# A change to a kernel

A Trainium2 kernel in raw Bass. Each change is traced through the code before it is run; then its result is given, and at the end why.

## The inputs

From the reference program:

~~~python
D_MODEL = 2048
BATCH = 1
SEQ = 256
DEPTH = 2
CHUNK = 64
QBLOCK = 128
N_A_LAYERS = DEPTH // 2
N_B_LAYERS = DEPTH - N_A_LAYERS
EXPAND = 2
W_A = EXPAND * D_MODEL
POOL_WINDOWS = (2, 4, 8, 16)
N_POOL_GROUPS = len(POOL_WINDOWS)
G_A = W_A // N_POOL_GROUPS
N_HEADS = 16
QK_NOPE = 128
QK_ROPE = 64
QK_HEAD = QK_NOPE + QK_ROPE
V_HEAD = 128
KV_LORA = 512
Q_LORA = 512
W_B = N_HEADS * V_HEAD
ROPE_THETA = 10000.0
EPS = 1e-6
DEPTH_2 = 1
HEAD_DIM = 64
A_HEADS = 16
A_KV_HEADS = 2
WINDOW = 128
BLOCK = 128
B_HEADS = 16
KV_RANK = 256
IDX_HEADS = 16
IDX_DIM = 64
TOPK_MAX = 256
NUM_BUCKETS = 32
MAX_DISTANCE = 128
D_FF = 5632
CONV_WIDTH = 3
NEG_INF = -1e30
IDX_SCALE = IDX_DIM ** -0.5 * IDX_HEADS ** -0.5
MIX_WIDTH = (A_HEADS + B_HEADS) * HEAD_DIM
A_Q = A_HEADS * HEAD_DIM
A_KV = A_KV_HEADS * HEAD_DIM
B_Q = B_HEADS * HEAD_DIM
I_Q = IDX_HEADS * IDX_DIM
IN_WIDTH = A_Q + 2 * A_KV + B_Q + KV_RANK + I_Q + IDX_DIM + IDX_HEADS
_drawn_inputs = setup_inputs
def setup_inputs(seed=0):
    out = dict(first_inputs(seed))
    for name, value in second_inputs(seed + 1).items():
        if name != "x":
            out[name + "_2"] = value
    return out
def setup_inputs(seed=0):
    import zlib
    import numpy as np
    out = dict(_drawn_inputs(seed))
    spreads = {}
    factors = {'a_norm_g': 3.294,
     'a_scale': 4.562,
     'kv_norm_g': 8.0,
     'kv_latent_g': 8.0,
     'k_norm_g': 8.0,
     'b_norm_g': 8.0,
     'b_q_latent_g': 8.0,
     'b_q_norm_g': 8.0,
     'norm_attn_2': 17.196,
     'attn_sinks_2': 64.0,
     'kv_norm_2': 64.0,
     'norm_ffn_2': 33.792,
     'conv_b_2': 62.104,
     'norm_final_2': 7.812,
     'b_mod_2': 3.54,
     'rel_bias_2': 8.0}
    for name, (base, spread) in spreads.items():
        noise = np.random.default_rng([zlib.crc32(name.encode()), seed]).standard_normal(out[name].shape)
        drawn = base * np.exp(spread * noise) if base else spread * noise
        out[name] = __import__('jax').numpy.asarray(drawn.astype(out[name].dtype))
    for name, factor in factors.items():
        out[name] = (out[name] * factor).astype(out[name].dtype)
    return out
~~~

## The kernel

This version passes the check below. Parts that the changes do not touch are left out, as marked.

~~~python
from contextlib import ExitStack
import numpy as np
import concourse.bass as bass
from concourse import mybir
F32 = mybir.dt.float32
F32R = mybir.dt.float32r
I32 = mybir.dt.int32
ALU = mybir.AluOpType
ACT = mybir.ActivationFunctionType
AX = mybir.AxisListType
P = 128
TOK = 256
HALVES = TOK // P
D = 2048
KD = D // P
# ... lines 16 to 18 left out
GROUPS = len(POOL_WINDOWS)
# ... lines 20 to 22 left out
HEADS = 16
NOPE, ROPE, VD, LORA = 128, 64, 128, 512
QK = NOPE + ROPE
CHUNK = 64
PAIRS = HEADS // 2
# ... lines 28 to 33 left out
DFF = 5632
KF = DFF // P
FBLOCKS = DFF // 512
# ... lines 37 to 42 left out
RING = 4
AHEAD = 3
SLAB_K = 2
SLAB_N = 512
SLAB = SLAB_K * SLAB_N
SC = P + TOK
V_A_NORM, V_A_SCALE, V_KV_NORM, V_KV_LAT, V_B_NORM, V_Q_LAT = 0, 16, 48, 64, 68, 84
V_NORM_ATTN, V_C, V_KV_NORM2, V_KN, V_QN, V_KR, V_QR, V_KRS, V_QRS = 88, 104, 120, 122, 123, 124, 125, 126, 127
V_BMOD, V_NORM_FFN, V_NORM_FIN, V_CONV, V_CONVB = 128, 224, 240, 256, 256 + 3 * KF
V_ROWS = V_CONVB + KF
# ... lines 53 to 57 left out
def constants():
# ... lines 59 to 82 left out
    cols, at = {}, 0
# ... lines 84 to 87 left out
SB_END = 229344
LOW, MOD_AT, W_AT, MID, H_AT, FAR = 16512, 73824, 82048, 114816, 148288, 181056
MOD_RING = 3
# ... lines 91 to 100 stand in the diff
    def step(self, n=1):
        self.k += n
    def value(self, add=0):
        return self.k + add
    def total(self):
        return self.k
    def slot(self, ring):
        return self.k % ring
    def turn(self, ring, add=0):
        return self.k // ring + add
def two_block_kernel(nc, t, out, cols):
    fixed = ExitStack()
    with fixed:
        def home(start, end):
            at = [start]
            def sb(name, shape, dt=F32):
                tile = nc.alloc_sbuf_tensor_at(name, shape, dt, offset=at[0])
                at[0] += -(-4 * int(np.prod(shape[1:])) // 32) * 32
                assert at[0] <= end, (name, at[0], end)
                return tile
            return sb
        def sem(name):
            return fixed.enter_context(nc.semaphore(name))
        low = home(LOW, MOD_AT)
        xT = low("xT", [P, KD, TOK])
        raw = [low(f"raw{s}", [P, SLAB]) for s in range(RING)]
        tmp = [low(f"tmp{s}", [P, 4, TOK]) for s in range(2)]
        table = low("table", [P, t["consts"].shape[1]])
        vec = low("vec", [P, V_ROWS])
        ones = low("ones", [P, TOK])
        eps = low("eps", [P, 1])
        rms_std = low("rms_std", [P, TOK])
        rms_inv = low("rms_inv", [P, TOK])
        mod = low("mod", [P, 6, KD])
        gain1 = low("gain1", [P, KD])
        gain2 = low("gain2", [P, KD])
# ... lines 137 to 143 left out
        x_ms = low("x_ms", [P, HALVES])
        x_inv = low("x_inv", [P, HALVES])
# ... lines 146 to 151 left out
        h_hi = h_sb("h_hi", [P, KD, TOK], F32R)
        h_lo = h_sb("h_lo", [P, KD, TOK], F32R)
# ... lines 154 to 158 left out
        acc = [fixed.enter_context(nc.psum_tensor(f"acc{s}", [P, 4, TOK], F32)) for s in range(2)]
        sums = fixed.enter_context(nc.psum_tensor("sums", [P, 2, 512], F32))
        side = fixed.enter_context(nc.psum_tensor("side", [P, 2, 512], F32))
        rms_sum, lat_sum = sums[:, 0, 0:TOK], sums[:, 1, 0:TOK]
        acc_banks = [a[:, :, :].rearrange("p (b j) t -> p b (j t)", b=2) for a in acc]
        bias_lines = nc.dram_tensor("bias_lines", [2 * HEADS, P, SC], F32)
        pos = home(MOD_RAW_AT - 1024, MOD_RAW_AT)("pos", [P, TOK], I32)
        mid = home(MID, H_AT)
        x_tok = mid("x_tok", [P, HALVES, D])
        rows = [mid(f"vec_rows{s}", [P, P]) for s in range(4)]
        mid, far = home(MID, H_AT), home(FAR, MOD_RAW_AT - 1024)
# ... lines 170 to 176 left out
        hk_hi = home(FAR, FAR + 16384)("hk_hi", [P, KD, TOK], F32R)
        hk_lo = home(MID, MID + 16384)("hk_lo", [P, KD, TOK], F32R)
        mid = home(MID, H_AT)
        gate_b = mid("gate_b", [P, HEADS, TOK])
        kq = [mid(f"kq{s}", [P, 4, TOK]) for s in range(2)]
# ... lines 182 to 187 stand in the diff
        qr_swap = mid("qr_swap", [P, TOK])
        qr_sq = mid("qr_sq", [P, TOK])
        m_root = mid("m_root", [P, 8])
# ... lines 191 to 208 left out
        mid = home(MID, H_AT)
# ... lines 210 to 214 left out
        bias = far("bias", [P, HEADS, TOK])
# ... lines 216 to 233 left out
        prob = [late(f"prob{s}", [P, 2, SC]) for s in range(AHEAD)]
        mid, far = home(MID, H_AT), home(FAR, SB_END)
# ... lines 236 to 242 stand in the diff
        hi_ready = sem("hi_ready")
        lo_ready = sem("lo_ready")
        slab_used = sem("slab_used")
        acc_taken = [sem(f"acc_taken{s}") for s in range(2)]
        ident_in, table_in, vec_in, rel_in, pos_in, bias_in, bias_out, sinks_in = map(sem, (
            "ident_in", "table_in", "vec_in", "rel_in", "pos_in", "bias_in", "bias_out", "sinks_in"))
        rope_rows_in = sem("rope_rows_in")
        x_in = [sem(f"x_in{m}") for m in range(4)]
        const_set, x_turned, vec_turned, vec_ready, line_sum, line_ready = map(sem, (
# ... lines 252 to 257 stand in the diff
        y_hi_ready, y_lo_ready = map(sem, ("y_hi_ready", "y_lo_ready"))
        csilu_ready, mod_summed, mod_ready = map(sem, ("csilu_ready", "mod_summed", "mod_ready"))
        mod_landed = [sem(f"mod_landed{s}") for s in range(MOD_RING)]
        lat_sq, lat_stat, lat_std, lat_norm, lat_hi_ready, lat_lo_ready = map(sem, (
            "lat_sq", "lat_stat", "lat_std", "lat_norm", "lat_hi_ready", "lat_lo_ready"))
        angle_ready, trig_ready, kr_ready, kr_done = map(sem, ("angle_ready", "trig_ready", "kr_ready", "kr_done"))
        m_ksq, m_sq, m_swapped, m_folded, gate_ready, m_stat, m_std, m_recip, m_diag_ready, m_spread, m_kinv_ready, m_qk, m_score, m_max_ready, m_exp, m_prob_ready, \
            m_turned, m_turned_in, m_pv, m_out_ready, m_mix_hi, mix_lo = map(sem, (
                "m_ksq", "m_sq", "m_swapped", "m_folded", "gate_ready", "m_stat", "m_std", "m_recip", "m_diag_ready", "m_spread", "m_kinv_ready", "m_qk", "m_score", "m_max_ready",
                "m_exp", "m_prob_ready", "m_turned", "m_turned_in", "m_pv", "m_out_ready", "m_mix_hi", "mix_lo"))
        side_done, side_taken, bias_ready = map(sem, ("side_done", "side_taken", "bias_ready"))
        idx_dots, idx_relu, idx_added = map(sem, ("idx_dots", "idx_relu", "idx_added"))
        att = []
        for kind in ("win", "sel"):
# ... lines 272 to 280 stand in the diff
            w = tile[:, 0:SLAB_K * 2 * QK].rearrange("p (k n) -> p k n", k=SLAB_K)
# ... lines 282 to 291 left out
        def _(sp):
# ... lines 293 to 375 left out
            def ff_down(i):
                for m in range(4):
                    stream(down, SLAB_N, i * SLAB_N, m * SLAB_N)
            ff_up(0)
            for i in range(FBLOCKS // 2):
                for a in range(2):
                    ff_up(i * 2 + (a + 1))
                    ff_down(i * 2 + a)
# ... lines 384 to 393 stand in the diff
                for rep in range(2):
                    gp.dma_start(rows[0][row:row + 1, rep * ROPE:(rep + 1) * ROPE], g[NOPE:QK].unsqueeze(0)).then_inc(rope_rows_in, 16)
                    for half in range(2):
                        lo = rep * ROPE + half * (ROPE // 2)
# ... lines 398 to 405 left out
            loads = Count()
            for v in range(6):
                for j in range(MOD_TILES):
                    slot = loads.slot(MOD_RING)
                    if loads.total() >= MOD_RING:
                        gp.wait_ge(mod_used, loads.value(1 - MOD_RING))
# ... lines 412 to 417 stand in the diff
                                 tab(kind).unsqueeze(1).broadcast_to([P, HEADS, TOK]), ALU.add).then_inc(bias_ready, 1)
            def scale(kind):
                for p in range(TILES):
                    gp.wait_ge(att[kind]["inv"], p + 1)
                    pr, inv = prob[p % AHEAD], a_inv[p % AHEAD]
# ... lines 423 to 431 left out
        def _(act):
            slabs, done, macros, groups, lats = (Count() for _ in range(5))
            def split(n):
                for _ in range(n):
                    s = slabs.slot(RING)
                    act.wait_ge(raw_landed[s], slabs.turn(RING, 1) * 16)
                    act.wait_ge(slab_used, slabs.value(1))
                    act.activation(w_hi[s][:, :], raw[s][:, :], ACT.Copy).then_inc(hi_ready, 1)
                    slabs.step()
# ... lines 441 to 462 left out
            for r, at, n, v in vec_src:
# ... lines 464 to 498 stand in the diff
                act.wait_ge(x_in[m], 16)
                for half in range(HALVES):
# ... lines 501 to 512 left out
            def split_to(n):
                split(n - slabs.total())
# ... lines 515 to 542 left out
            at = GROUP_AT[GROUPS]
            split_to(at + 1)
# ... lines 545 to 551 stand in the diff
                act.wait_ge(acc_taken[macros.slot(2)], macros.turn(2, 2))
                macros.step()
            def latent(a, b):
                after_taken()
                act.activation(b[:, :, :], a[:, :, :], ACT.Square).then_inc(lat_sq, 1)
                lats.step()
            def latent_split(a, hi, k):
                act.wait_ge(lat_stat, lats.value())
                act.activation(rms_std[:, :], lat_sum, ACT.Sqrt, bias=eps[:, :], scale=1.0 / (k * P)).then_inc(lat_std, 1)
                act.wait_ge(lat_norm, lats.value())
                act.activation(hi[:, :, :], a[:, 0:k, :], ACT.Copy).then_inc(lat_hi_ready, 1)
            def swap_halves(o, x):
                for n in range(2):
                    to, x0 = n * ROPE, x[n]
# ... lines 566 to 579 stand in the diff
            latent(kq[0], kq[1])
# ... lines 581 to 600 left out
            def bias_store(n):
                h = slice(n * HEADS // 2, (n + 1) * HEADS // 2)
                act.dma_start(bias_lines[h, :, :], lines[h, :].unsqueeze(1).broadcast_to([HEADS // 2, P, SC])).then_inc(bias_out, 16)
# ... lines 604 to 661 left out
            for i in range(PAIRS // 2 - 1):
                for a in range(2):
# ... lines 664 to 669 left out
                    m_hi(i * 2 + a)
# ... lines 671 to 677 stand in the diff
            m_hi(PAIRS - 2)
# ... lines 679 to 681 left out
            m_turn_in()
# ... lines 683 to 704 stand in the diff
            split(4)
            latent_split(tmp[1], lat_hi, 2)
# ... lines 707 to 751 left out
            split(16)
# ... lines 753 to 763 stand in the diff
                macros.step()
                act.activation(conv_silu[:, :, :], conv[:, :, :], ACT.Silu).then_inc(conv_silu_ready, 1)
            def ff_g(a):
# ... lines 767 to 792 stand in the diff
            dve.sem_inc(lo_ready, RING)
            for s in acc_taken:
# ... lines 795 to 797 left out
            def link(ins):
                steps.step()
                ins.then_inc(dve_step, 1)
                dve.wait_ge(dve_step, steps.value())
# ... lines 802 to 816 left out
            def split(n):
                for _ in range(n):
                    s = slabs.slot(RING)
                    dve.wait_ge(hi_ready, slabs.value(1))
                    dve.tensor_tensor(w_lo[s][:, :], raw[s][:, :], f32(w_hi[s][:, :]), ALU.subtract).then_inc(lo_ready, 1)
                    slabs.step()
                    mod_tiles()
# ... lines 824 to 839 left out
            def col(c, n=1, rows=P):
                return vec[0:rows, c:c + n]
# ... lines 842 to 853 left out
                last = dve.tensor_scalar(rms_std[:, half * P:(half + 1) * P], tab("ident"), x_inv[:, half:half + 1], None, ALU.mult)
            last.then_inc(x_diag, 1)
            def norm_root():
# ... lines 857 to 868 stand in the diff
                        if inv is not None:
                            last = dve.scalar_tensor_tensor(part(j)[:, n, :], xT[:, c, :], gain(c), inv, ALU.mult, ALU.mult)
                        else:
# ... lines 872 to 879 stand in the diff
                    else:
                        for n in range(2):
# ... lines 882 to 900 stand in the diff
                s = product(n_slabs)
                if scale is None:
                    taken(dve.tensor_tensor(xT[:, bass.ds(m, 4), :], acc[s][:, :, :], xT[:, bass.ds(m, 4), :], ALU.add))
                else:
                    for n in range(4):
                        x = flat(xT[:, bass.ds(m + n, 1), :])
                        last = dve.scalar_tensor_tensor(x, acc[s][:, n, :], mod[:, scale, bass.ds(m + n, 1)], x, ALU.mult, ALU.add)
                    taken(last)
            mods = Count()
            def take_mod(v):
                mods.step()
                dve.wait_ge(mod_summed, mods.value())
                m = flat(mod[:, bass.ds(v, 1), :])
                dve.tensor_tensor(m, side[:, 1, 0:KD], vec[:, bass.ds(v * KD + V_BMOD, KD)], ALU.add).then_inc(mod_ready, 1)
# ... lines 915 to 917 left out
            def split_to(n):
                split(n - slabs.total())
# ... lines 920 to 964 left out
            for g in range(GROUPS):
# ... lines 966 to 974 left out
                if g:
                    for m in range(4):
                        split_to(at + 24 + 4 * m)
                        add_product(4, 4 * m)
# ... lines 979 to 993 stand in the diff
                lats.step()
# ... lines 995 to 1038 left out
            for m in range(4):
# ... lines 1040 to 1042 left out
                if m == 1:
                    rope_angles()
# ... lines 1045 to 1057 stand in the diff
                dve.wait_ge(m_swapped, pairs.value())
                s = product(2)
# ... lines 1060 to 1113 left out
            for i in range(PAIRS // 2 - 1):
                for a in range(2):
# ... lines 1116 to 1120 left out
                    m_gate(i * 2 + a)
                    m_soft()
# ... lines 1123 to 1128 stand in the diff
            m_low(PAIRS - 2)
            m_soft()
            m_scale()
            split(3)
            dve.wait_ge(mix_lo, PAIRS - 1)
# ... lines 1134 to 1150 stand in the diff
                macros.step(2)
            split(4)
# ... lines 1153 to 1193 left out
                    dve.tensor_tensor(h_lo[:, c, :], sums[:, p % 2, 0:TOK], f32(h_hi[:, c, :]), ALU.subtract).then_inc(sm["mix_lo"], 1)
# ... lines 1195 to 1244 left out
            link(dve.tensor_scalar(sel[:, :], sel[:, :], -1.0, -NEG, ALU.add, ALU.mult))
            for m in range(1, 4):
# ... lines 1247 to 1266 stand in the diff
                link(last)
# ... lines 1268 to 1307 stand in the diff
            pe.sem_inc(slab_used, RING)
            pe.sem_inc(m_pv, 2)
            ident = tab("ident")
            def mm(o, lhsT, rhs, start=False, stop=False):
                return pe.matmul(o, lhsT, rhs, start=start, stop=stop, skip_group_check=True)
            def w_slot(k, n):
                s = slabs.slot(RING)
                hi = w_hi[s][:, 0:k * n].rearrange("p (k n) -> p k n", k=k)
# ... lines 1316 to 1323 left out
            def gemm(n_slabs, x_hi, x_lo, tiles, k=SLAB_K, n=SLAB_N, before=None, x0=0):
                a = acc[set_free()]
                for s in range(n_slabs):
                    hi, lo = w_slot(k, n)
                    if before:
                        before(s)
                    for i, (c0, rows) in enumerate(tiles):
                        o = a[0:rows, i, :]
                        for kk in range(k):
                            x = s * k + kk + x0
                            first = s == 0 and kk == 0 and i % 2 == 0
                            end = s == n_slabs - 1 and kk == k - 1 and (i % 2 == 1 or i == len(tiles) - 1)
                            mm(o, hi[:, kk, c0:c0 + rows], x_hi[:, x, :], start=first)
                            mm(o, hi[:, kk, c0:c0 + rows], x_lo[:, x, :])
                            last = mm(o, lo[:, kk, c0:c0 + rows], x_hi[:, x, :], stop=end)
                    last.then_inc(slab_used, 1)
                    slabs.step()
            four = [(i * P, P) for i in range(4)]
            def sum_squares(k_tiles, o, x, first, end):
# ... lines 1343 to 1353 stand in the diff
                return before
# ... lines 1355 to 1373 left out
            def mod_sum():
                mods.step()
                pe.wait_ge(mod_used, mods.value() * MOD_TILES)
                if mods.total() > 1:
                    pe.wait_ge(mod_ready, mods.value())
                for n in range(KD):
                    last = mm(side[:, 1, n:n + 1], mod_acc[:, n * P:(n + 1) * P], ones[:, 0:1], start=n == 0, stop=n == KD - 1)
                last.then_inc(mod_summed, 1)
# ... lines 1382 to 1394 left out
            for g in range(GROUPS):
# ... lines 1396 to 1401 left out
                for m in range(2):
                    gemm(4, pool_hi, pool_lo, four, before=pooled)
# ... lines 1404 to 1410 stand in the diff
                pe.wait_ge(lat_sq, lats.value())
                sum_squares(k, lat_sum, x, True, True).then_inc(lat_stat, 1)
# ... lines 1413 to 1419 left out
            pe.wait_ge(mod_ready, 4)
            mm(side[0:2 * HEADS, 1, 0:SC], rel[:, :], tab("onehot", rows=BUCKETS), start=True, stop=True).then_inc(line_sum, 1)
# ... lines 1422 to 1435 stand in the diff
                    hi, lo = w_slot(2, 512)
# ... lines 1437 to 1486 left out
            def m_output(slot):
                pe.wait_ge(m_turned_in, heads.value())
                for e in range(2):
                    d = slice(e * VD, (e + 1) * VD)
                    last = weigh(sums[:, 0, e * TOK:(e + 1) * TOK], vs[slot][:, 0, d], vs[slot][:, 1, d], m_probT[:, e, :], e == 0, e == 1)
# ... lines 1492 to 1497 stand in the diff
                        o = side[:, e, lo:lo + n]
                        mm(o, kq[slot][:, 2 + e, tok], kq[slot][:, e, 0:n], start=half == 0)
# ... lines 1500 to 1528 left out
            def last_pair(s):
                if s == 0:
                    pe.wait_ge(mix_lo, PAIRS - 1)
# ... lines 1532 to 1534 left out
                    m_output(1)
# ... lines 1536 to 1545 stand in the diff
            mod_sum()
            gemm(8, h_hi, h_lo, four, before=lambda s: s == 2 and latent_sum(tmp[0], 2))
            by = macros.total() - 2
            pe.wait_ge(acc_taken[by % 2], by // 2 + 2)
            pe.wait_ge(mod_ready, 7)
# ... lines 1551 to 1640 left out
            for s in range(2):
                pe.wait_ge(acc_taken[s], (macros.total() + 1 - s) // 2 + 1)
            attention(1)
            pe.wait_ge(att[1]["mix_lo"], TILES)
# ... lines 1645 to 1651 stand in the diff
                    gemm(8, h_hi, h_lo, four, before=before)
            def ff_down(a):
                ffs.step()
                pe.wait_ge(f_lo_ready, ffs.value())
                for m in range(4):
                    gemm(2, f_hi[a], f_lo[a], four)
            ff_up(h_ready(32))
            for i in range(FBLOCKS // 2):
# ... lines 1660 to 1677 stand in the diff
          "w_out_2", "norm_ffn_2", "w_up_2", "conv_w_2", "conv_b_2", "w_down_2", "norm_final_2")
# ... lines 1679 to 1691 left out
~~~

## The check

Each version is built for the chip and then run in the instruction-level simulator with its race detector on. The run must end, and the outputs must be finite and agree with the reference within bounds. A version can fail by a data race, a semaphore race, a deadlock, NaN or inf, wrong values, a read of memory that it has not written, or a refusal by the build. The simulator fills memory that was never written with NaN and refuses most reads of bytes that still belong to an earlier tile.

## Change 1, to the kernel above

~~~diff
--- before.py
+++ after.py
@@ -91,10 +91,17 @@
 MOD_RAW_AT = SB_END - MOD_RING * 4096
 GROUP_AT = [0] + [40 + 56 * g for g in range(GROUPS)]
 MOD_TILES = 2 * KD
-MOD_FROM = (4, 70, 130, 190, 255, 319)
-MOD_END = (64, 124, 184, 249, 313, 377)
+KV_AT, PAIRS_AT, OUT_AT, IN2_AT, MIX_AT, FF_AT = 224, 273, 305, 337, 399, 431
+MOD_PACE = ((4, 0), (64, 32), (70, 32), (124, 64), (130, 64), (184, 96), (190, 96), (206, 106), (241, 106), (269, 128),
+            (279, 128), (333, 160), (343, 160), (383, 192))
+MOD_HELD = 106
 def mod_due(n):
-    return sum(max(0, min(MOD_TILES, (n - a) * MOD_TILES // (b - a))) for a, b in zip(MOD_FROM, MOD_END))
+    due = 0
+    for (a, x), (b, y) in zip(MOD_PACE, MOD_PACE[1:]):
+        due = max(due, x + min(y - x, (n - a) * (y - x) // (b - a))) if n >= a else due
+    return due
+def ff_at(i):
+    return FF_AT + (16 + 24 * (i - 1) if i else 0)
 class Count:
     def __init__(self):
         self.k = 0
@@ -182,6 +189,8 @@
         m_prob = mid("m_prob", [P, 2, SC])
         m_probT = mid("m_probT", [P, 2, SC])
         m_diag = mid("m_diag", [P, 2 * TOK])
+        k_squares = home(MID + 16384, H_AT)
+        k_sq = [k_squares(f"k_sq{m}", [P, 4, TOK]) for m in range(4)]
         mid = far = home(FAR, FAR + 16384)
         lat_inv = mid("lat_inv", [P, TOK])
         m_out = mid("m_out", [P, 2, TOK])
@@ -236,7 +245,8 @@
         conv = mid("conv", [P, 4, TOK])
         conv_silu = mid("conv_silu", [P, 4, TOK])
         f_raw = mid("f_raw", [P, 4, TOK])
-        y_tok = [mid(f"y_tok{s}", [P, HALVES, 512]) for s in range(2)]
+        y_tok = [mid(f"y_tok{m}", [P, HALVES, 512]) for m in range(4)]
+        x_gained = [conv, conv_silu, f_raw, mid("x_gained3", [P, 4, TOK])]
         f_hi = [far(f"f_hi{s}", [P, 4, TOK], F32R) for s in range(2)]
         f_lo = [far(f"f_lo{s}", [P, 4, TOK], F32R) for s in range(2)]
         raw_landed = [sem(f"raw_landed{s}") for s in range(RING)]
@@ -252,6 +262,7 @@
             "const_set", "x_turned", "vec_turned", "vec_ready", "line_sum", "line_ready"))
         x_ready = sem("x_ready")
         x_squared, x_meaned, x_diag, x_spread = map(sem, ("x_squared", "x_meaned", "x_diag", "x_spread"))
+        sq_added = sem("sq_added")
         sq_ready, sq_summed, std_ready, norm_ready, h_hi_ready, h_lo_ready = map(sem, (
             "sq_ready", "sq_summed", "std_ready", "norm_ready", "h_hi_ready", "h_lo_ready"))
         pool_ready, pool_hi_ready, pool_lo_ready = map(sem, ("pool_ready", "pool_hi_ready", "pool_lo_ready"))
@@ -272,9 +283,10 @@
             att.append({n: sem(f"{kind}_{n}") for n in (
                 "score", "max", "exp", "inv", "prob", "turned", "turned_in", "pv", "mix_hi", "mix_lo")})
         conv_silu_ready, f_hi_ready, f_lo_ready = map(sem, ("conv_silu_ready", "f_hi_ready", "f_lo_ready"))
-        fin_ready, fin_turned = sem("fin_ready"), sem("fin_turned")
-        y_stored = [sem(f"y_stored{s}") for s in range(2)]
+        fin_ready, fin_turned, fin_inv = map(sem, ("fin_ready", "fin_turned", "fin_inv"))
         y_copied = sem("y_copied")
+        y_scaled = [sem(f"y_scaled{m}") for m in range(4)]
+        y_stored = sem("y_stored")
         dve_step = sem("dve_step")
         mod_used = sem("mod_used")
         def query_parts(tile, split):
@@ -384,10 +396,9 @@
             ff_down(FBLOCKS - 1)
             out_v = out[0].rearrange("(h p) d -> p h d", p=P)
             for m in range(4):
-                sp.wait_ge(y_copied, m + 1)
-                sp.dma_start(out_v[:, :, m * 512:(m + 1) * 512], y_tok[m % 2][:, :, :]).then_inc(y_stored[m % 2], 16)
-            for s in range(2):
-                sp.wait_ge(y_stored[s], 32)
+                sp.wait_ge(y_scaled[m], 1)
+                sp.dma_start(out_v[:, :, m * 512:(m + 1) * 512], y_tok[m][:, :, :]).then_inc(y_stored, 16)
+            sp.wait_ge(y_stored, 64)
         @block.gpsimd
         def _(gp):
             for row, swapped, g in ((V_KR, V_KRS, t["k_norm_g"]), (V_QR, V_QRS, t["b_q_norm_g"][0])):
@@ -412,6 +423,12 @@
                     gp.dma_start(mod_raw[slot][:, :], w_mod[(j // 2) * P:(j // 2 + 1) * P, bass.ds(v * D + (j % 2) * 1024, 1024)])\
                         .then_inc(mod_landed[slot], 16)
                     loads.step()
+                    if loads.total() == MOD_HELD + MOD_RING:
+                        for m in range(1, 4):
+                            gp.wait_ge(sq_ready, m + 1)
+                            if m > 1:
+                                gp.wait_ge(sq_added, m - 1)
+                            gp.tensor_tensor(k_sq[0][:, :, :], k_sq[0][:, :, :], k_sq[m][:, :, :], ALU.add).then_inc(sq_added, 1)
             def bias_mask(kind, n):
                 gp.wait_ge(bias_in, 16 * (n + 1))
                 gp.tensor_tensor(bias[:, :, :], bias[:, :, :],
@@ -464,35 +481,34 @@
                 act.dma_start(rows[r][at:at + n, :], v.rearrange("(r c) -> r c", c=P)).then_inc(vec_in, 16)
             def sqrt_table():
                 act.activation(warm[:, :], eps[:, :], ACT.Sqrt)
-            def square(m, buffers=tmp):
-                if m >= 2:
-                    act.wait_ge(sq_summed, groups.value(-1))
-                act.activation(buffers[m % 2][:, :, :], xT[:, 4 * m:4 * m + 4, :], ACT.Square).then_inc(sq_ready, 1)
-                groups.step()
-            def tiles_final(m):
+            sq_adds = Count()
+            def square(m, o):
+                act.activation(o[:, :, :], xT[:, 4 * m:4 * m + 4, :], ACT.Square).then_inc(sq_ready, 1)
+            def square_added(m):
                 by = macros.total() - 4 + m
                 act.wait_ge(acc_taken[by % 2], by // 2 + 2)
+                if m >= 2:
+                    act.wait_ge(sq_added, sq_adds.value(m - 1))
+                square(m, tmp[min(m, 1)])
             def root():
+                groups.step()
                 act.wait_ge(sq_summed, groups.value())
                 act.activation(rms_std[:, :], rms_sum, ACT.Sqrt, bias=eps[:, :], scale=1.0 / D).then_inc(std_ready, 1)
-            def squares():
-                for m in range(4):
-                    tiles_final(m)
-                    square(m)
-                root()
             norms = Count()
-            def h_split(shift=None, hi=h_hi):
+            def h_part(j, shift=None, hi=h_hi):
+                norms.step()
+                act.wait_ge(norm_ready, norms.value())
+                x = tmp[j // 2 % 2][:, j % 2 * 2:j % 2 * 2 + 2, :]
+                if shift is None:
+                    last = act.activation(hi[:, 2 * j:2 * j + 2, :], x, ACT.Copy)
+                else:
+                    for n in range(2):
+                        c = 2 * j + n
+                        last = act.activation(hi[:, c, :], x[:, n, :], ACT.Identity, bias=mod[:, shift, c:c + 1])
+                last.then_inc(h_hi_ready, 1)
+            def h_split(shift=None):
                 for j in range(KD // 2):
-                    norms.step()
-                    act.wait_ge(norm_ready, norms.value())
-                    x = tmp[j // 2 % 2][:, j % 2 * 2:j % 2 * 2 + 2, :]
-                    if shift is None:
-                        last = act.activation(hi[:, 2 * j:2 * j + 2, :], x, ACT.Copy)
-                    else:
-                        for n in range(2):
-                            c = 2 * j + n
-                            last = act.activation(hi[:, c, :], x[:, n, :], ACT.Identity, bias=mod[:, shift, c:c + 1])
-                    last.then_inc(h_hi_ready, 1)
+                    h_part(j, shift)
             act.wait_ge(const_set, 1)
             sqrt_table()
             for m in range(4):
@@ -545,7 +561,12 @@
             y_split(0)
             split_to(at + 5)
             y_split(1)
-            split_to(at + 20)
+            sqrt_table()
+            for m in range(4):
+                split_to(at + 9 + 4 * m)
+                for j in (2 * m, 2 * m + 1):
+                    h_part(j, hi=hk_hi)
+                square(m, k_sq[m])
             done.step(16)
             macros.step(4)
             def after_taken():
@@ -566,14 +587,12 @@
                     act.activation(o[to:to + 32, :], x0[32:64, :], ACT.Copy)
                     last = act.activation(o[to + 32:to + 64, :], x0[0:32, :], ACT.Copy)
                 return last
-            h_split(hi=hk_hi)
-            split(4)
-            for m in range(2):
-                square(m, kq)
-            h_split()
-            split(4)
-            for m in range(2, 4):
-                square(m, kq)
+            split_to(KV_AT + 7)
+            for j in range(KD // 2):
+                h_part(j)
+                if j < 5:
+                    split(1)
+            sq_adds.step(3)
             root()
             split(1)
             done.step(8 + 1 + 8)
@@ -671,7 +690,6 @@
                     q_set = m_stage_q()
                     m_exps()
                     m_swap(q_set)
-            bias_store(1)
             split(2)
             m_roots()
             m_turn_in()
@@ -683,22 +701,31 @@
             split(1)
             m_hi(PAIRS - 1)
             split(1)
-            split(28)
             done.step(32)
             macros.step(4)
             def bias_load(n):
                 act.dma_start(bias[:, :, :], bass.AP(tensor=bias_lines, offset=n * HEADS * P * SC + P - 1,
                                                      ap=[[SC - 1, P], [P * SC, HEADS], [1, TOK]])).then_inc(bias_in, 16)
-            squares()
-            act.wait_ge(bias_out, 32)
-            bias_load(0)
-            bias_store(2)
+            sqrt_table()
+            for m in range(4):
+                split_to(OUT_AT + min(13 + 8 * m, 36))
+                square_added(m)
+                if m == 0:
+                    bias_store(1)
+                if m == 2:
+                    act.wait_ge(bias_out, 32)
+                    act.wait_ge(mix_lo, PAIRS)
+                    bias_load(0)
+            sq_adds.step(2)
+            root()
             h_split(0)
             for i in range(3):
                 for m in range(2):
                     split(8)
                     s = product(8)
                     taken(act.activation(proj[:, bass.ds(i * 8 + m * 4, 4), :], acc[s][:, :, :], ACT.Copy))
+                if i == 0:
+                    bias_store(2)
             act.activation(tmp[0][:, 0:2, :], proj[:, T_C:T_C + 2, :], ACT.Square).then_inc(lat_sq, 1)
             lats.step()
             bias_store(3)
@@ -753,11 +780,14 @@
             done.step(16)
             macros.step(4)
             attention(1)
-            for i in range(2):
-                split(8)
-                done.step(8)
-                macros.step(2)
-            squares()
+            done.step(16)
+            macros.step(4)
+            sqrt_table()
+            for m in range(4):
+                split_to(MIX_AT + 16 + min(9 + 4 * m, 20))
+                square_added(m)
+            sq_adds.step(2)
+            root()
             h_split(3)
             def ff_u():
                 act.wait_ge(acc_taken[macros.slot(2)], macros.turn(2, 2))
@@ -767,26 +797,31 @@
                 act.wait_ge(acc_taken[macros.slot(2)], macros.turn(2, 2))
                 macros.step()
                 act.activation(f_hi[a][:, :, :], f_raw[:, :, :], ACT.Copy).then_inc(f_hi_ready, 1)
-            split(8)
-            ff_u()
-            split(8)
-            ff_g(0)
-            for i in range(FBLOCKS // 2):
-                for a in range(2):
-                    split(8)
-                    ff_u()
-                    split(8)
-                    ff_g(1 - a)
-                    split(8)
+            for i in range(FBLOCKS):
+                split_to(ff_at(i) + 15)
+                ff_u()
+                split_to(ff_at(i) + 21)
+                ff_g(i % 2)
+                if i:
                     macros.step(4)
-            split(8 - RING)
+            split_to(FF_AT + 24 * FBLOCKS)
             macros.step(4)
-            squares()
-            for m in range(4):
-                act.wait_ge(fin_turned, m + 1)
-                if m >= 2:
-                    act.wait_ge(y_stored[m % 2], 16)
-                act.activation(y_tok[m % 2][:, :, :], acc_banks[m % 2], ACT.Copy).then_inc(y_copied, 1)
+            sqrt_table()
+            for m in range(3):
+                square_added(m)
+            act.wait_ge(fin_turned, 1)
+            act.activation(y_tok[0][:, :, :], side[:, :, :], ACT.Copy).then_inc(y_copied, 1)
+            square_added(3)
+            act.wait_ge(fin_turned, 2)
+            act.activation(y_tok[1][:, :, :], side[:, :, :], ACT.Copy).then_inc(y_copied, 1)
+            groups.step()
+            act.wait_ge(sq_summed, groups.value())
+            act.activation(x_ms[:, :], sums[:, 0, 0:HALVES], ACT.Sqrt, bias=eps[:, :], scale=1.0 / D).then_inc(std_ready, 1)
+            act.wait_ge(fin_turned, 3)
+            act.wait_ge(fin_inv, 1)
+            for half in range(HALVES):
+                last = act.activation(y_tok[2][:, half, :], acc_banks[macros.slot(2)][:, half, :], ACT.Copy, scale=x_inv[:, half:half + 1])
+            last.then_inc(y_scaled[2], 1)
         @block.vector
         def _(dve):
             slabs, done, macros, norms, lats, steps = (Count() for _ in range(6))
@@ -857,12 +892,11 @@
                 norms.step()
                 dve.wait_ge(std_ready, norms.value())
                 link(dve.reciprocal(rms_inv[:, :], rms_std[:, :]))
-            def norm(gain, shift=None, inv=rms_inv[:, :], hi=h_hi, lo=h_lo):
-                first = h_lows.total()
+            def norm_parts(first, gain, shift=None, inv=rms_inv[:, :], hi=h_hi, lo=h_lo):
                 def part(j):
                     return tmp[j // 2 % 2][:, j % 2 * 2:j % 2 * 2 + 2, :]
                 def scaled(j):
-                    if j >= 4:
+                    if first + j >= 4:
                         dve.wait_ge(h_lo_ready, first + j - 3)
                     for n in range(2):
                         c = 2 * j + n
@@ -872,8 +906,7 @@
                             last = dve.tensor_scalar(part(j)[:, n, :], xT[:, c, :], gain(c), None, ALU.mult)
                     last.then_inc(norm_ready, 1)
                 def low(j):
-                    h_lows.step()
-                    dve.wait_ge(h_hi_ready, h_lows.value())
+                    dve.wait_ge(h_hi_ready, first + j + 1)
                     c = 2 * j
                     if shift is None:
                         last = dve.tensor_tensor(lo[:, c:c + 2, :], part(j), f32(hi[:, c:c + 2, :]), ALU.subtract)
@@ -882,19 +915,28 @@
                             last = dve.scalar_tensor_tensor(lo[:, c + n, :], part(j)[:, n, :], mod[:, shift, c + n:c + n + 1],
                                                             f32(hi[:, c + n, :]), ALU.add, ALU.subtract)
                     last.then_inc(h_lo_ready, 1)
+                return scaled, low
+            def norm(first, gain, shift=None, inv=rms_inv[:, :]):
+                scaled, low = norm_parts(first, gain, shift, inv)
                 scaled(0)
                 scaled(1)
                 for j in range(KD // 2):
                     low(j)
                     if j + 2 < KD // 2:
                         scaled(j + 2)
-            h_lows = Count()
+            sq_adds, squares = Count(), Count()
+            def add_squares(m):
+                if m >= 2:
+                    dve.wait_ge(sq_added, sq_adds.value())
+                dve.wait_ge(sq_ready, squares.value(m + 1))
+                sq_adds.step()
+                dve.tensor_tensor(tmp[0][:, :, :], tmp[0][:, :, :], tmp[1][:, :, :], ALU.add).then_inc(sq_added, 1)
             dve.wait_ge(vec_turned, 1)
             dve.tensor_copy(vec[:, :], side[:, 0, 0:V_ROWS]).then_inc(vec_ready, 1)
             norms.step()
             dve.wait_ge(vec_ready, 1)
             dve.wait_ge(x_spread, 1)
-            norm(lambda c: col(V_A_NORM + c), inv=rms_sum)
+            norm(0, lambda c: col(V_A_NORM + c), inv=rms_sum)
             split(RING - 1)
             link(dve.memset(csum[:, :, 0:PAD], 0.0))
             def add_product(n_slabs, m, scale=None):
@@ -979,15 +1021,34 @@
                         if (g, m) in ((1, 3), (2, 3)):
                             take_mod(g - 1)
                 gated(g)
+            def added():
+                by = macros.total() - 1
+                dve.wait_ge(acc_taken[by % 2], by // 2 + 2)
+            scaled, low = norm_parts(8, lambda c: col(V_KV_NORM + c), inv=None, hi=hk_hi, lo=hk_lo)
+            dve.wait_ge(y_lo_ready, ys.value())
             for m in range(4):
                 split_to(GROUP_AT[GROUPS] + 8 + 4 * m)
                 if m == 0:
                     take_mod(2)
                 add_product(4, 4 * m)
-            norm(lambda c: col(V_KV_NORM + c), inv=None, hi=hk_hi, lo=hk_lo)
-            split(4)
-            norm(lambda c: col(V_B_NORM + c), inv=None)
-            split(4)
+                added()
+                scaled(2 * m)
+                scaled(2 * m + 1)
+                split(1)
+                low(2 * m)
+                split(1)
+                low(2 * m + 1)
+            scaled, low = norm_parts(16, lambda c: col(V_B_NORM + c), inv=None)
+            scaled(0)
+            scaled(1)
+            for j in range(KD // 2):
+                low(j)
+                if j + 2 < KD // 2:
+                    scaled(j + 2)
+                if j < 6:
+                    split(1)
+            sq_adds.step(3)
+            squares.step(4)
             norm_root()
             inv4 = rms_inv[:, :].unsqueeze(1).broadcast_to([P, 4, TOK])
             def latent(a, k, gain, hi, lo, src=None, inv=lat_inv):
@@ -1045,13 +1106,12 @@
                 if m == 2:
                     rope_keys()
                 s = product(8)
-                if m == 1:
-                    take_mod(3)
                 if m >= 2:
                     dve.wait_ge(gate_ready, m - 1)
                 taken(dve.tensor_tensor(tmp[m % 2][:, :, :], acc[s][:, :, :], inv4, ALU.mult))
             latent(kq[0], 4, V_Q_LAT, q_hi, q_lo)
             dve.wait_ge(lat_lo_ready, 2)
+            dve.scalar_tensor_tensor(gain1[:, :], mod[:, 1, :], 1.0, col(V_NORM_ATTN, KD), ALU.add, ALU.mult)
             pairs, heads = Count(), Count()
             def m_take_q(slot):
                 pairs.step()
@@ -1123,6 +1183,7 @@
                     m_scale()
                     m_low(i * 2 + a)
             m_take_q(1)
+            take_mod(3)
             split(2)
             m_reciprocals()
             m_gate(PAIRS - 2)
@@ -1134,17 +1195,17 @@
             m_gate(PAIRS - 1)
             m_low(PAIRS - 1)
             split(1 + 4)
-            add_product(8, 0)
-            for m in range(1, 4):
-                split(8)
-                if m == 1:
-                    take_mod(4)
+            for m in range(4):
+                split_to(OUT_AT + 12 + 8 * m)
                 add_product(8, 4 * m)
-            dve.wait_ge(mod_ready, 6)
+                if m in (1, 2):
+                    split(2)
+                    add_squares(m)
+            squares.step(4)
+            norm_root()
+            norm(24, lambda c: gain1[:, c:c + 1], shift=0)
+            take_mod(4)
             dve.scalar_tensor_tensor(gain2[:, :], mod[:, 4, :], 1.0, col(V_NORM_FFN, KD), ALU.add, ALU.mult)
-            link(dve.scalar_tensor_tensor(gain1[:, :], mod[:, 1, :], 1.0, col(V_NORM_ATTN, KD), ALU.add, ALU.mult))
-            norm_root()
-            norm(lambda c: gain1[:, c:c + 1], shift=0)
             for i in range(3):
                 split(16)
                 done.step(16)
@@ -1247,20 +1308,23 @@
                 split(4)
                 add_product(4, 4 * m, scale=2)
             attention(1)
-            for i in range(2):
-                for m in range(2):
-                    split(4)
-                    add_product(4, i * 8 + 4 * m, scale=2)
+            for m in range(4):
+                split_to(MIX_AT + 16 + 8 + 4 * m)
+                add_product(4, 4 * m, scale=2)
+                if m in (1, 2):
+                    split(2)
+                    add_squares(m)
+            squares.step(4)
             norm_root()
-            norm(lambda c: gain2[:, c:c + 1], shift=3)
+            norm(32, lambda c: gain2[:, c:c + 1], shift=3)
             ffs = Count()
             def ff_conv(i):
                 ffs.step()
                 s = product(8)
                 def tap(w, n):
-                    return vec[:, bass.ds(i * 4 + (V_CONV + w * KF + n), 1)]
+                    return col(V_CONV + w * KF + i * 4 + n)
                 for n in range(4):
-                    last = dve.tensor_scalar(conv[:, n, :], acc[s][:, n, :], tap(2, n), vec[:, bass.ds(i * 4 + (V_CONVB + n), 1)], ALU.mult, ALU.add)
+                    last = dve.tensor_scalar(conv[:, n, :], acc[s][:, n, :], tap(2, n), col(V_CONVB + i * 4 + n), ALU.mult, ALU.add)
                 link(last)
                 for n in range(4):
                     last = dve.scalar_tensor_tensor(conv[:, n, 1:TOK], acc[s][:, n, 0:TOK - 1], tap(1, n), conv[:, n, 1:TOK], ALU.mult, ALU.add)
@@ -1268,40 +1332,47 @@
                 for n in range(4):
                     last = dve.scalar_tensor_tensor(conv[:, n, 2:TOK], acc[s][:, n, 0:TOK - 2], tap(0, n), conv[:, n, 2:TOK], ALU.mult, ALU.add)
                 taken(last)
-            def ff_gate(a):
+            def ff_gate():
                 s = product(8)
                 dve.wait_ge(conv_silu_ready, ffs.value())
                 taken(dve.tensor_tensor(f_raw[:, :, :], acc[s][:, :, :], conv_silu[:, :, :], ALU.mult))
             def ff_low(a):
                 dve.wait_ge(f_hi_ready, ffs.value())
                 dve.tensor_tensor(f_lo[a][:, :, :], f_raw[:, :, :], f32(f_hi[a][:, :, :]), ALU.subtract).then_inc(f_lo_ready, 1)
-            split(8)
-            ff_conv(0)
-            split(8)
-            ff_gate(0)
-            ff_low(0)
-            for i in range(FBLOCKS // 2):
-                for a in range(2):
-                    split(8)
-                    ff_conv(i * 2 + (a + 1))
-                    split(8)
-                    ff_gate(1 - a)
-                    ff_low(1 - a)
+            for i in range(FBLOCKS):
+                split_to(ff_at(i) + 12)
+                ff_conv(i)
+                split_to(ff_at(i) + 20)
+                ff_gate()
+                split_to(ff_at(i) + 21)
+                ff_low(i % 2)
+                if i:
                     for m in range(4):
-                        split(2)
+                        split_to(ff_at(i) + 22 + 2 * m)
                         add_product(2, 4 * m, scale=5)
+            split_to(FF_AT + 24 * FBLOCKS)
+            dve.wait_ge(f_lo_ready, FBLOCKS)
             for m in range(4):
-                if m < 2:
-                    split(2)
                 add_product(2, 4 * m, scale=5)
-            norm_root()
-            for m in range(4):
-                if m >= 2:
-                    dve.wait_ge(fin_turned, m - 1)
+                added()
                 for n in range(4):
-                    last = dve.scalar_tensor_tensor(tmp[m % 2][:, n, :], xT[:, 4 * m + n, :], col(V_NORM_FIN + 4 * m + n),
-                                                    rms_inv[:, :], ALU.mult, ALU.mult)
+                    last = dve.tensor_scalar(x_gained[m][:, n, :], xT[:, 4 * m + n, :], col(V_NORM_FIN + 4 * m + n), None, ALU.mult)
                 last.then_inc(fin_ready, 1)
+                if m in (1, 2):
+                    add_squares(m)
+            norms.step()
+            dve.wait_ge(std_ready, norms.value())
+            dve.reciprocal(x_inv[:, :], x_ms[:, :]).then_inc(fin_inv, 1)
+            dve.wait_ge(fin_inv, 1)
+            for m in range(2):
+                dve.wait_ge(y_copied, m + 1)
+                for half in range(HALVES):
+                    last = dve.tensor_scalar(y_tok[m][:, half, :], y_tok[m][:, half, :], x_inv[:, half:half + 1], None, ALU.mult)
+                last.then_inc(y_scaled[m], 1)
+            dve.wait_ge(fin_turned, 4)
+            for half in range(HALVES):
+                last = dve.tensor_scalar(y_tok[3][:, half, :], acc_banks[(macros.total() + 1) % 2][:, half, :], x_inv[:, half:half + 1], None, ALU.mult)
+            last.then_inc(y_scaled[3], 1)
         @block.tensor
         def _(pe):
             slabs, macros, groups, h_groups, lats = (Count() for _ in range(5))
@@ -1343,11 +1414,15 @@
                 for n in range(k_tiles):
                     last = mm(o, ones[:, 0:P], x[:, n, :], start=first and n == 0, stop=end and n == k_tiles - 1)
                 return last
-            def norm_sums(buffers=tmp):
-                for m in range(4):
-                    groups.step()
-                    pe.wait_ge(sq_ready, groups.value())
-                    sum_squares(4, rms_sum, buffers[m % 2], m == 0, m == 3).then_inc(sq_summed, 1)
+            squares, sq_adds = Count(), Count()
+            def norm_sums(buffers, adds):
+                squares.step(4)
+                sq_adds.step(adds)
+                pe.wait_ge(sq_added, sq_adds.value())
+                for b in buffers[:-1]:
+                    sum_squares(4, rms_sum, b, True, False)
+                pe.wait_ge(sq_ready, squares.value())
+                sum_squares(4, rms_sum, buffers[-1], len(buffers) == 1, True).then_inc(sq_summed, 1)
             def h_ready(base):
                 def before(s):
                     pe.wait_ge(h_lo_ready, base + s + 1)
@@ -1404,7 +1479,7 @@
                 pools.step(2)
             pool_out()
             gemm(8, hk_hi, hk_lo, four, before=h_ready(8))
-            norm_sums(kq)
+            norm_sums([k_sq[0]], 3)
             gemm(1, hk_hi, hk_lo, [(0, ROPE)], k=KD, n=ROPE)
             def latent_sum(x, k):
                 lats.step()
@@ -1422,14 +1497,12 @@
             for i in range(2):
                 for m in range(2):
                     gemm(8, h_hi, h_lo, four)
-                    if i == 0 and m == 0:
-                        pe.wait_ge(line_ready, 1)
-                        mod_sum()
             latent_sum(kq[1], 4)
+            pe.wait_ge(line_ready, 1)
+            mod_sum()
             pairs, heads = Count(), Count()
             pe.wait_ge(lat_lo_ready, 1)
             pe.wait_ge(kr_done, 1)
-            pe.wait_ge(mod_ready, 5)
             def m_keys(between=None):
                 a = acc[set_free()]
                 for s in range(2):
@@ -1492,6 +1565,7 @@
                 last.then_inc(m_pv, 1)
             def m_scores(slot):
                 pe.wait_ge(m_qk, pairs.value(1))
+                pe.wait_ge(mod_ready, 5)
                 for e in range(2):
                     for half, (lo, n) in enumerate(((0, P), (P, TOK))):
                         tok = slice(half * P, (half + 1) * P)
@@ -1536,10 +1610,10 @@
                 if s == 7:
                     pe.wait_ge(mix_lo, PAIRS)
             gemm(8, h_hi, h_lo, four, before=last_pair)
-            mod_sum()
             for m in range(1, 4):
                 gemm(8, h_hi, h_lo, four)
-            norm_sums()
+            norm_sums(tmp, 2)
+            mod_sum()
             for i in range(3):
                 for m in range(2):
                     gemm(8, h_hi, h_lo, four, before=h_ready(24))
@@ -1645,7 +1719,7 @@
             for i in range(2):
                 for m in range(2):
                     gemm(4, h_hi, h_lo, four, x0=TILES)
-            norm_sums()
+            norm_sums(tmp, 2)
             ffs = Count()
             def ff_up(before=None):
                 for m in range(2):
@@ -1660,18 +1734,32 @@
                 for a in range(2):
                     ff_up()
                     ff_down(a)
-            ff_down(0)
-            norm_sums()
-            for s in range(2):
-                pe.wait_ge(acc_taken[s], (macros.total() + 1 - s) // 2 + 1)
-            for m in range(4):
+            def turn_out(m, o):
                 pe.wait_ge(fin_ready, m + 1)
-                if m >= 2:
-                    pe.wait_ge(y_copied, m - 1)
                 for half in range(HALVES):
                     for n in range(4):
-                        last = pe.transpose(acc_banks[m % 2][:, half, n * P:(n + 1) * P], tmp[m % 2][:, n, half * P:(half + 1) * P], ident)
+                        last = pe.transpose(o[:, half, n * P:(n + 1) * P], x_gained[m][:, n, half * P:(half + 1) * P], ident)
                 last.then_inc(fin_turned, 1)
+            def token_squares(b, first, end):
+                for n in range(4):
+                    for half in range(HALVES):
+                        last = mm(sums[:, 0, half:half + 1], b[:, n, half * P:(half + 1) * P], ones[:, 0:1],
+                                  start=first and n == 0 and half == 0, stop=end and n == 3 and half == 1)
+                return last
+            ffs.step()
+            pe.wait_ge(f_lo_ready, ffs.value())
+            for m in range(4):
+                gemm(2, f_hi[0], f_lo[0], four)
+                if m == 2:
+                    turn_out(0, side)
+            pe.wait_ge(y_copied, 1)
+            turn_out(1, side)
+            pe.wait_ge(sq_added, sq_adds.value(2))
+            token_squares(tmp[0], True, False)
+            turn_out(2, acc_banks[macros.slot(2)])
+            pe.wait_ge(sq_ready, squares.value(4))
+            token_squares(tmp[1], False, True).then_inc(sq_summed, 1)
+            turn_out(3, acc_banks[(macros.total() + 1) % 2])
 INPUTS = ("x", "positions", "a_norm_g", "a_w_in", "a_w_group", "a_scale", "a_w_out", "kv_norm_g", "kv_w_a", "kv_latent_g",
           "kv_w_b", "k_norm_g", "b_norm_g", "b_w_in", "b_q_latent_g", "b_w_q_b", "b_q_norm_g", "b_w_out", "c_2",
           "w_mod_2", "b_mod_2", "norm_attn_2", "w_in_2", "attn_sinks_2", "kv_norm_2", "w_uk_2", "w_uv_2", "rel_bias_2",
~~~

### Trace

1. Hunks in order.
- Constants: `MOD_PACE`, `MOD_HELD` and slab marks replace `MOD_FROM` and `MOD_END`.
- `k_sq`: four 4096-byte tiles at MID+16384.
- `y_tok` grows to four tiles, with `x_gained` on conv, conv_silu, f_raw and one new tile.
- Semaphores: `sq_added`, `fin_inv`, `y_scaled`, `y_stored`.
- SP: output stores wait on `y_scaled`.
- GpSimd: three adds into `k_sq[0]` after load 109.
- ACT: `square`, `square_added`, `h_part`; squares interleaved with splits; `bias_store(1)`, `bias_load(0)` and `bias_store(2)` move; new tail.
- DVE: `norm_parts`, `add_squares`, interleaved `scaled`/`low`; `take_mod(3)` and `take_mod(4)` move; gain1 and gain2 move; new tail.
- PE: `norm_sums(buffers, adds)`; fourth and fifth `mod_sum` move; the `mod_ready` 5 wait moves into `m_scores`; new tail with `token_squares` and `turn_out`.

2. Space. `k_sq` runs 114816+16384 = 131200 to 147584, below H_AT 148288. The feed-forward tiles are conv, conv_silu and f_raw (12288), four `y_tok` (16384) and `x_gained3` (4096): 32768, ending at 147584. Both fit.

3. Can GpSimd wait for ever before its adds? GROUP_AT[4] = 40+56*3 = 208. The load that makes the total 109 waits for `mod_used` 106, and `mod_due` reaches 106 at slab 206 and stays there until 241. Tiles 107 to 109 are already loaded. Tile 110 falls due at slab 247, since (247-241)*22//28 = 4. The adds need `sq_ready` 2, 3, 4; ACT squares at 217, 221, 225, 229, before 247. The adds' own waits on `sq_added` 1 and 2 order the read-modify-writes. SBUF operands are legal on GpSimd. This closes at `if loads.total() == MOD_HELD + MOD_RING:`.

4. Does the interleaving at 208 to 236 stall? ACT slab k needs slab k-4 used. For m=0 DVE reaches 216 while ACT reaches 217. DVE then adds, runs `scaled(0)` and `scaled(1)`, and splits slab 216; `low(0)` waits for `h_hi_ready` 9, which `h_part(0)` gives. DVE's slab 217 comes from ACT's next split, after `square(0)`. For m=3, ACT's slab 228 needs 224 used; that gemm waits for `h_lo_ready` 9 and the lo of slab 224, both given by DVE during m=0 and m=2. In the second norm ACT's slab 235 needs 231, split by DVE at j=1. No cycle here. Whether the early tiles under `hk_lo` and `k_sq` are dead by then depends on left-out lines.

5. Square counts. After the kv norm `sq_ready` is 4 and `sq_added` 3. In the out phase ACT squares m=0 into tmp[0] and m=1 into tmp[1]. DVE waits for 6 and adds (4). ACT's m=2 waits for 4, DVE waits for 7 and adds (5), and ACT's m=3 waits for 5. PE waits for 5 and 8. For m=1, DVE's `split(2)` takes 325 and 326; ACT gets past `square_added(1)` because the add's `acc_taken` has fired. These counts agree.

6. The moved mod 3. PE now runs
`latent_sum(kq[1], 4)`, `pe.wait_ge(line_ready, 1)`, `mod_sum()`,
and `m_scores` opens with
`pe.wait_ge(m_qk, pairs.value(1))`, `pe.wait_ge(mod_ready, 5)`.
What value does `mod_ready` have there? `take_mod` increments it once. The second `mod_sum` waits for 2 when only `take_mod(0)` has run, so one increment comes from elsewhere. The other waits fit that: 4 before `line_sum`, which overwrites side bank 1 after `take_mod(2)`; 6 on DVE before mod[:, 4] was read after `take_mod(4)`; 7 on PE in the next phase. After `take_mod(v)` the value is v+2, so 5 means that `take_mod(3)` has run.

7. Where is `take_mod(3)` now? The old call in the query loop, under `if m == 1:`, is removed. The new one follows `m_take_q(1)` and precedes `split(2)`, `m_reciprocals()`, `m_gate(PAIRS - 2)`. That is after `for i in range(PAIRS // 2 - 1)`, three trips of two pairs, with `m_gate`, `m_soft`, `m_scale`, `m_low(i * 2 + a)` inside. Could DVE finish the loop without any score? On the first trip `m_low(0)` makes the low half of pair 0's mix, and ACT's `m_hi(0)` makes the high half. The mix comes from PE's `m_output`, which weighs `m_probT`; that is the turned probability, made by `m_soft` and `m_exps` from the scores. PE's first `m_scores` waits for `mod_ready` 5.

8. Following it: DVE passes `take_mod(2)`, so `mod_ready` is 4, and runs the queries without a take. PE's fourth `mod_sum` needs `mod_used` 128; the pace reaches 128 at slab 269, before 273, and `mod_ready` 4 is met, so `mod_summed` becomes 4. PE then does the keys and stops in the first `m_scores` at 4 < 5. DVE waits for pair 0's scores. ACT waits in turn on DVE's maximum. GpSimd's loads cannot raise `mod_ready`. The increment that PE needs sits six pairs further along on DVE's queue, and the Trainium skill describes that queue as strict FIFO, so nothing can bring it forward. The bodies of `m_soft` and `m_low` are left out, but the data flow of pair 0 admits no other order. The three engines wait on each other for ever.

9. Could the old placement show the wait to be harmless? In the old code the take came at m==1 of the query loop and PE waited for 5 before `m_keys`, so the count was met ahead of the pairs. Only the new order is circular.

10. Remaining places. The old `dve.wait_ge(mod_ready, 6)` is gone, and gain2 reads mod[:, 4] straight after `take_mod(4)`. The Trainium skill warns that DVE program order alone does not make a same-engine read-after-write safe, so this is a possible race unless left-out lines 915 to 917 hold a wait. It lies in the out phase, after the stall. gain1's early read of mod[:, 1] is ordered: `take_mod(2)` waited for the third `mod_summed`, which PE gave only after `mod_ready` 3. In the tail, `y_tok[0]` and `y_tok[1]` are written by ACT, then scaled after `y_copied`; `x_inv` is read after `fin_inv`; tiles 2 and 3 read separate acc pairs.

11. Ranking. The circular wait over `mod_ready` 5 holds on every schedule and is met at the first pair's scores. The gain2 read comes later and is only possible. The forecast is a run that stops with PE in `m_scores` and DVE in its first pair.

Verdict before the run: it deadlocks (chance of passing: 5 in 100).

### Result

The version deadlocked.

~~~text
DeadlockException: Deadlock detected!
simulate(): machine quiescent with 49 timeline(s) still parked — deadlock:
  core 0 I-16061: parked on SemWait { wait: SyncWait { sync_type: semaphore, id: 147, ant_name: Some("mod_ready"), wait_mode: sem_ge_imm, wait_value: Some(5), wait_reg: None }, receive_overhead_ns: 29 }
  core 0 I-1890: parked on SemWait { wait: SyncWait { sync_type: semaphore, id: 222, ant_name: Some("mod_used"), wait_mode: sem_ge_imm, wait_value: Some(131), wait_reg: None }, receive_overhead_ns: 8 }
  core 0 I-3135: parked on SemWait { wait: SyncWait { sync_type: semaphore, id: 170, ant_name: Some("m_spread"), wait_mode: sem_ge_imm, wait_value: Some(1), wait_reg: None }, receive_overhead_ns: 8 }
[cut]
~~~

## Trying a fix

Steps 6 to 8 found this: PE's first `m_scores` is parked at `mod_ready` 5, with `take_mod(3)` behind six pairs on DVE. GpSimd's `mod_used` 131 is starved. The repair takes before pair 0, after PE's fourth sum. Step 10's unwaited gain2 read gets its wait back.

~~~diff
--- before.py
+++ after.py
@@ -1112,4 +1112,5 @@
             latent(kq[0], 4, V_Q_LAT, q_hi, q_lo)
             dve.wait_ge(lat_lo_ready, 2)
+            take_mod(3)
             dve.scalar_tensor_tensor(gain1[:, :], mod[:, 1, :], 1.0, col(V_NORM_ATTN, KD), ALU.add, ALU.mult)
             pairs, heads = Count(), Count()
@@ -1184,5 +1185,4 @@
                     m_low(i * 2 + a)
             m_take_q(1)
-            take_mod(3)
             split(2)
             m_reciprocals()
@@ -1206,4 +1206,5 @@
             norm(24, lambda c: gain1[:, c:c + 1], shift=0)
             take_mod(4)
+            dve.wait_ge(mod_ready, 6)
             dve.scalar_tensor_tensor(gain2[:, :], mod[:, 4, :], 1.0, col(V_NORM_FFN, KD), ALU.add, ALU.mult)
             for i in range(3):
~~~

By slab 273 DVE has released all 128 tiles, and its latent already needed the PE sum in front of the fourth `mod_sum`, so the early take can finish and `mod_ready` reaches 5 before any score. The fifth group starts only after slab 279. The added wait for 6 counts what `take_mod(4)` just gave. The remaining risk is a race over reused tiles or a fault in the new tail, which the stall hid. Chance of passing: 76 in 100.

The patched version passed the check.

The pass confirms that the early take ends the circular wait. The third hunk was not run alone; "unwaited" guesses at lines 915 to 917, so its wait may be more order than needed. "By slab 273 DVE has released all 128 tiles" rests on the left-out `mod_tiles`. The patch gives up the change's later place for `take_mod(3)`, yet keeps it after the query loop. The patched version was not run on a chip.

## Why change 1 failed

The rule comes from the code: an increment that a wait needs must not sit on its queue behind work that needs, even through another engine, what the waiter does only after that wait. Before the change the take stood at `m == 1` of the query loop, ahead of every pair, and that protected the wait. A chip would hang too, since `mod_ready` never gets past 4 and the Trainium skill gives VectorE a strict FIFO queue.

The trace in hindsight. The forecast was right, and steps 6 to 8 decided it. Step 8 rested partly on the left-out `m_soft` and `m_low`; its "waits for pair 0's scores" for DVE and "waits in turn on DVE's maximum" for ACT are not confirmed, since the message shows a wait on `m_spread` 1, whose engine it does not name and which the trace did not foresee.

Step 10's possible second fault, `gain2` read straight after `take_mod(4)`, stands in the failing version's printed lines; the patched version has `dve.wait_ge(mod_ready, 6)` there. Whether it would have been reported was not run. The doubt in step 4 about tiles under `hk_lo` and `k_sq` is settled only for the simulator, by the patched version's pass.

To carry over. When a change moves a wait or the step that raises its count, list what stands ahead of that step on its own queue and check that none of it needs work behind the wait; a right total does not show this.
